# A change to a kernel

A Trainium2 kernel in raw Bass. Each change is traced through the code before it is run; then its result is given, and at the end why.

## The inputs

From the reference program:

~~~python
D_MODEL = 2048
BATCH = 1
SEQ = 256
DEPTH = 1
N_MIXERS = 2
GM_WIDTH = D_MODEL
GM_GROUPS = 8
GM_GROUP_DIM = GM_WIDTH // GM_GROUPS
GM_CHUNK = 128
NSA_HEAD_DIM = 128
NSA_HEADS = D_MODEL // NSA_HEAD_DIM
NSA_KV_HEADS = 4
NSA_GQA = NSA_HEADS // NSA_KV_HEADS
CMP_LEN = 32
CMP_STRIDE = 16
SEL_BLK = 64
SEL_TOPN = 16
SEL_LOCAL = 2
WINDOW = 512
Q_BLK = 128
FORCE = 1.0e4
NSA_Q_DIM = NSA_HEADS * NSA_HEAD_DIM
NSA_KV_DIM = NSA_KV_HEADS * NSA_HEAD_DIM
NSA_IN_DIM = NSA_Q_DIM + 6 * NSA_KV_DIM + 3 * NSA_HEADS
N_GROUPS = 4
EXP_PER_GROUP = 8
N_EXPERTS = N_GROUPS * EXP_PER_GROUP
TOP_K = 2
D_EXPERT = 512
MOE_BLK = 256
EPS = 1e-6
NEG = -1e30
kernel_name = "hybrid_gmlp_nsa_hmoe"
_drawn_inputs = setup_inputs
def setup_inputs(seed: int = 0) -> dict:
    key = jax.random.key(seed)
    keys = list(jax.random.split(key, 32))
    def nrm(shape, scale):
        return jax.random.normal(keys.pop(), shape, jnp.float32) * scale
    n_a = (DEPTH + N_MIXERS - 1) // N_MIXERS
    n_b = DEPTH // N_MIXERS
    Dh = NSA_HEAD_DIM
    return {
        "x": nrm((BATCH, SEQ, D_MODEL), 1.0),
        "norm_mix": 1.0 + nrm((DEPTH, D_MODEL), 0.02),
        "norm_ffn": 1.0 + nrm((DEPTH, D_MODEL), 0.02),
        "norm_final": 1.0 + nrm((D_MODEL,), 0.02),
        "a_w_in": nrm((n_a, D_MODEL, 2 * GM_WIDTH), D_MODEL ** -0.5),
        "a_ln_g": 1.0 + nrm((n_a, GM_WIDTH), 0.02),
        "a_ln_b": nrm((n_a, GM_WIDTH), 0.02),
        "a_w_s": nrm((n_a, GM_GROUPS, GM_CHUNK, GM_CHUNK), GM_CHUNK ** -0.5),
        "a_b_s": 1.0 + nrm((n_a, GM_GROUPS, GM_CHUNK), 0.02),
        "a_w_out": nrm((n_a, GM_WIDTH, D_MODEL), GM_WIDTH ** -0.5),
        "b_w_in": nrm((n_b, D_MODEL, NSA_IN_DIM), D_MODEL ** -0.5),
        "b_ck_pe": nrm((n_b, CMP_LEN, Dh), 0.1),
        "b_ck_w1": nrm((n_b, CMP_LEN * Dh, Dh), (CMP_LEN * Dh) ** -0.5),
        "b_ck_w2": nrm((n_b, Dh, Dh), Dh ** -0.5),
        "b_cv_pe": nrm((n_b, CMP_LEN, Dh), 0.1),
        "b_cv_w1": nrm((n_b, CMP_LEN * Dh, Dh), (CMP_LEN * Dh) ** -0.5),
        "b_cv_w2": nrm((n_b, Dh, Dh), Dh ** -0.5),
        "b_w_out": nrm((n_b, NSA_Q_DIM, D_MODEL), NSA_Q_DIM ** -0.5),
        "r_w_group": nrm((DEPTH, D_MODEL, N_GROUPS), D_MODEL ** -0.5),
        "r_b_group": nrm((DEPTH, N_GROUPS), 0.01),
        "r_w_exp": nrm((DEPTH, D_MODEL, N_EXPERTS), D_MODEL ** -0.5),
        "r_b_exp": nrm((DEPTH, N_EXPERTS), 0.01),
        "e_w_gate": nrm((DEPTH, N_EXPERTS, D_MODEL, D_EXPERT), D_MODEL ** -0.5),
        "e_w_up": nrm((DEPTH, N_EXPERTS, D_MODEL, D_EXPERT), D_MODEL ** -0.5),
        "e_w_down": nrm((DEPTH, N_EXPERTS, D_EXPERT, D_MODEL), D_EXPERT ** -0.5),
    }
def setup_inputs(seed=0):
    import zlib
    import numpy as np
    out = dict(_drawn_inputs(seed))
    spreads = {}
    factors = {'norm_final': 7.455,
     'a_ln_g': 20.812,
     'a_ln_b': 18.211,
     'a_b_s': 10.853,
     'r_b_group': 20.909,
     'r_b_exp': 16.46,
     'norm_ffn': 6.285}
    for name, (base, spread) in spreads.items():
        noise = np.random.default_rng([zlib.crc32(name.encode()), seed]).standard_normal(out[name].shape)
        drawn = base * np.exp(spread * noise) if base else spread * noise
        out[name] = jnp.asarray(drawn.astype(out[name].dtype))
    for name, factor in factors.items():
        out[name] = (out[name] * factor).astype(out[name].dtype)
    return out
~~~

## The kernel

This version passes the check below. Parts that the changes do not touch are left out, as marked.

~~~python
from contextlib import ExitStack
import concourse.bass as bass
from concourse import mybir
# ... lines 4 to 9 stand in the diff
AX_X = mybir.AxisListType.X
P = 128
EPS = 1e-6
CAP = 32
BIG = 1.0e30
def hybrid_layer(nc, x, norm_mix, norm_ffn, norm_final, w_in, ln_g, ln_b, w_s, b_s, w_out,
                 r_w_group, r_b_group, r_w_exp, r_b_exp, e_gate, e_up, e_down, out):
    _, T, D = x.shape
    NT = T // P
    KD = D // P
    NBLK = 512
    NB = D // NBLK
    GRP = w_s.shape[1]
    GD = D // GRP
    NGRP = r_w_group.shape[2]
    NEXP = r_w_exp.shape[2]
    EPG = NEXP // NGRP
    NR = NGRP + NEXP
    FE = e_gate.shape[3]
    FT = FE // P
    KC = 4
    HC = 8
    NQ = P // CAP
    MAXP = T // CAP
    NCH = 6
    NSLOT = 10
    IN_ACC = 9
    NCHUNK = NCH * NEXP
# ... lines 38 to 42 left out
    with ExitStack() as ctx:
        def sem(name):
            return ctx.enter_context(nc.semaphore(name))
        def sb(name, shape, dt=F32, stack=ctx):
            return stack.enter_context(nc.sbuf_tensor(name, shape, dt))
        slot = [sb(f"slot{i}", [P, 4096]) for i in range(5)]
        h = sb("h", [P, NT, D])
        ident = sb("ident", [P, P])
        before = sb("before", [P, P], BF16)
        ones_bf = sb("ones_bf", [P, P], BF16)
        iota_cap = sb("iota_cap", [P, CAP])
        arena = sb("arena", [P, 2944])
        def part(lo, hi, pattern=None, **sizes):
# ... lines 56 to 61 left out
        sel = part(1536, 1664, "p (a t c) -> p a t c", a=2, t=NT)
# ... lines 63 to 65 left out
        w_router = part(0, KD * NR, "p (k n) -> p k n", k=KD)
        rt = part(KD * NR, KD * NR + 10 * NT * NEXP, "p (i t e) -> p i t e", i=10, t=NT)
        square = (part(576, 1088), part(1088, 1600))
        h_T = part(1920, 2944, "p (k t) -> p k t", k=KC)
# ... lines 70 to 81 left out
        sumsq_h = sb("sumsq_h", [P, NT, NB])
        sumsq_o = sb("sumsq_o", [P, NT, NB])
        eps_col = sb("eps_col", [P, 1])
        iota_e = sb("iota_e", [P, NT, NEXP])
        mask = sb("mask", [P, NT, NEXP], BF16)
        rank_of = sb("rank_of", [P, NT, NEXP])
        weight_of = sb("weight_of", [P, NT, NEXP])
        count_f = sb("count_f", [P, NEXP])
        n_extra_i = sb("n_extra_i", [P, 1], I32)
        pass_e_i = sb("pass_e_i", [P, MAXX], I32)
# ... lines 92 to 105 stand in the diff
            ws_raw = sb("ws_raw", [P, GRP, P], F32, mixer)
            ws_T = sb("ws_T", [P, GRP, P], F32, mixer)
            xT_first = sb("xT_first", [P, 2, KD // 2, T], F32R, mixer)
            w_raw = sb("w_raw", [P, 4, 2, NBLK], F32, mixer)
            xT_second = sb("xT_second", [P, 2, KD // 2, T], F32R, mixer)
            w_hi = sb("w_hi", [P, 2, 2, NBLK], F32R, mixer)
            w_lo = sb("w_lo", [P, 2, 2, NBLK], F32R, mixer)
        slot += [sb(f"slot{i}", [P, 4096]) for i in range(5, NSLOT)]
# ... lines 114 to 117 left out
        def xT_part(part, k, n):
            half, k = (xT_first, xT_second)[k // (KD // 2)], k % (KD // 2)
            return half[:, part, k, :] if n == 1 else half[:, part, k:k + n, :]
        def xhi(k, n=1):
            return xT_part(0, k, n)
        def xlo(k, n=1):
            return xT_part(1, k, n)
        OUT = ctx.enter_context(nc.psum_tensor("scattered_out", [P, NB * NBLK], F32))
        bank = [OUT[:, i * NBLK:(i + 1) * NBLK] for i in range(4)]
        bank += [ctx.enter_context(nc.psum_tensor(f"bank{i}", [P, NBLK], F32)) for i in range(4, 8)]
# ... lines 128 to 134 stand in the diff
        TRG = GU[:, 256:512]
        O_LAST = [XE, GU, TRX, Y]
        x_in = [sem(f"x_in{q}") for q in range(NB)]
        raw_in = [sem(f"raw_in{s}") for s in range(4)]
        chunk_in = [sem(f"chunk_in{s}") for s in range(NSLOT + 1)]
        last_in = sem("last_in")
        cols_in, cols_ps, cols_done, g_rows_in = sem("cols_in"), sem("cols_ps"), sem("cols_done"), sem("g_rows_in")
        ws_in, router_in, ln_in, final_in = sem("ws_in"), sem("router_in"), sem("ln_in"), sem("final_in")
        consts, ws_masked = sem("consts"), sem("ws_masked")
        xt_ps, xt_hi, xt_lo = sem("xt_ps"), sem("xt_hi"), sem("xt_lo")
        hi_done, lo_done, w_used = sem("hi_done"), sem("lo_done"), sem("w_used")
        v_ready, u_ready, y_done = sem("v_ready"), sem("u_ready"), sem("y_done")
        ln_step, ln_done, var_done, std_done = sem("ln_step"), sem("ln_done"), sem("var_done"), sem("std_done")
        wst_ps, wst_done = sem("wst_ps"), sem("wst_done")
        sv_ps, sv_done = sem("sv_ps"), sem("sv_done")
        yt_ps, yt_hi, yt_lo = sem("yt_ps"), sem("yt_hi"), sem("yt_lo")
        sumsq_x_done, rms_x_done, rstd_x_done = sem("sumsq_x_done"), sem("rms_x_done"), sem("rstd_x_done")
        h_done, sumsq_h_done = sem("h_done"), sem("sumsq_h_done")
        ht_ps, ht_act, ht_dve = sem("ht_ps"), sem("ht_act"), sem("ht_dve")
        router_w_ready, count_f_ready = sem("router_w_ready"), sem("count_f_ready")
        ssq_h_done, rms_h_done = sem("ssq_h_done"), sem("rms_h_done")
        logits_ps, mask_done, ranks_ps, exp_in, exp_done = (
            sem("logits_ps"), sem("mask_done"), sem("ranks_ps"), sem("exp_in"), sem("exp_done"))
        r_step, extra_ready, p_step, passes_ready = sem("r_step"), sem("extra_ready"), sem("p_step"), sem("passes_ready")
        w1_done, w2_done, weights_ready = sem("w1_done"), sem("w2_done"), sem("weights_ready")
        sel_ready, scat_ready, xe_ps, xe_ready = sem("sel_ready"), sem("scat_ready"), sem("xe_ps"), sem("xe_ready")
        xeT_ps, xeT_ready, scat_ps, scatT_ready = sem("xeT_ps"), sem("xeT_ready"), sem("scat_ps"), sem("scatT_ready")
        gu_half, gu_ps, gu_ready, tr_ps = sem("gu_half"), sem("gu_ps"), sem("gu_ready"), sem("tr_ps")
# ... lines 163 to 168 stand in the diff
        x_scattered, x_add, x_iota = sem("x_scattered"), sem("x_add"), sem("x_iota")
        acc_g_done, out_ready_act = sem("acc_g_done"), sem("out_ready_act")
        ssq_o_done, ssq_o_sum, rms_o_done, rstd_o_done, out_ready, out_stored = (
            sem("ssq_o_done"), sem("ssq_o_sum"), sem("rms_o_done"), sem("rstd_o_done"), sem("out_ready"), sem("out_stored"))
        def w_in_half(col, hc):
            return w_in[0, hc * 2 * P:(hc + 1) * 2 * P, bass.ds(col, NBLK)].rearrange("(j p) n -> p j n", p=P)
        def w_out_half(col, hc):
            return w_out[0, hc * 2 * P:(hc + 1) * 2 * P, col:col + NBLK].rearrange("(j p) n -> p j n", p=P)
        def expert_chunk(i):
            e, c = i // NCH, i % NCH
            if c < 4:
                w, a = (e_gate, e_up)[c % 2], c // 2
                return w[0, e, a * D // 2:(a + 1) * D // 2, :].rearrange("(p k) n -> p k n", k=8)
            return e_down[0, e, (c - 4) * 256:(c - 3) * 256, :].rearrange("(p b) n -> p b n", b=2)
        def chunk_at(i):
            if i < IN_ACC:
                return i, 0
            if i == IN_ACC:
                return NSLOT, 0
            if i == IN_ACC + 1:
                return NSLOT - 1, 0
            n = i - (IN_ACC + 2)
            return n % NSLOT, n // NSLOT + 1
        def chunk_tile(i):
            where = (slot + [acc[:, :, :].rearrange("p t d -> p (t d)")])[chunk_at(i)[0]]
            return where[:, :].rearrange("p (k n) -> p k n", k=8 if i % NCH < 4 else 2)
# ... lines 195 to 200 stand in the diff
                n_some = eng.value_load(n_extra_i[0:1, 0:1], min_val=1, max_val=MAXX)
                with eng.Fori(0, n_some) as i:
                    body(i)
                eng.nop()
            with eng.Else():
                eng.nop()
        def gather_columns(t, j):
            half = h[:, t, (j // 2) * D // 2:(j // 2 + 1) * D // 2].rearrange("q (p k) -> q p k", k=8)
            return half[:, :, (j % 2) * KC:(j % 2 + 1) * KC]
# ... lines 210 to 213 left out
        def _(sp):
            def load_half(src, n, hc, fresh=False):
                if not fresh:
                    sp.wait_ge(lo_done, HC * n + hc - 3)
                sp.dma_start(w_raw[:, hc % 4, :, :], src).then_inc(raw_in[hc % 4], 16)
            def load_chunk(i):
                sp.dma_start(chunk_tile(i), expert_chunk(i)).then_inc(chunk_in[chunk_at(i)[0]], 16)
            for q in range(NB):
                cols = slice(q * NBLK, (q + 1) * NBLK)
                sp.dma_start(h[:, :, cols], x[0, :, cols].rearrange("(t p) d -> p t d", p=P)).then_inc(x_in[q], 16)
                load_half(w_in_half(D, q), 0, q, fresh=True)
            for n in range(2 * NB):
# ... lines 226 to 230 left out
                if n == NB + 2:
                    sp.wait_ge(ln_done, NT * NB)
# ... lines 233 to 235 left out
            for n in range(NB):
                for hc in range(HC):
                    load_half(w_out_half(n * NBLK, hc), 2 * NB + n, hc)
                if n == 0:
                    sp.wait_ge(yt_ps, KD // 2)
                    load_chunk(5)
                if n == 1:
                    load_chunk(6)
            sp.wait_ge(w_used, 3 * NB * HC - HC // 2)
            load_chunk(7)
            sp.wait_ge(lo_done, 3 * NB * HC)
            load_chunk(8)
# ... lines 248 to 254 stand in the diff
                    load_chunk(i)
                else:
                    for b in range(2):
                        sp.dma_start(chunk_tile(i)[:, b, :], expert_chunk(i)[:, b, :]
                                     ).then_inc((chunk_in[chunk_at(i)[0]], last_in)[b], 16)
            sp.wait_ge(gu_ps, NEXP - 1)
            sp.dma_start(g_final, norm_final.rearrange("(a d) -> a d", a=1).partition_broadcast(P)).then_inc(final_in, 16)
            for t in range(NT):
                for j in range(2):
                    sp.wait_ge((out_ready, out_ready_act)[j], t + 1)
                    cols = slice(j * D // 2, (j + 1) * D // 2)
                    sp.dma_start(out[0, t * P:(t + 1) * P, cols], acc[:, t, cols]).then_inc(out_stored, 16)
            sp.wait_ge(out_stored, 16 * NT * 2)
        @block.gpsimd
        def _(pool):
# ... lines 270 to 274 left out
            pool.wait_ge(lo_done, HC // 2)
            pool.dma_start(ws_raw[:, :, :], w_s[0].rearrange("g t s -> t g s")).then_inc(ws_in, 16)
            pool.dma_start(w_router[:, :, 0:NGRP], r_w_group[0].rearrange("(k p) n -> p k n", p=P)).then_inc(router_in, 16)
            pool.dma_start(w_router[:, :, NGRP:NR], r_w_exp[0].rearrange("(k p) n -> p k n", p=P)).then_inc(router_in, 16)
            pool.dma_start(b_router[:, 0:NGRP], r_b_group.partition_broadcast(P)).then_inc(router_in, 16)
            pool.dma_start(b_router[:, NGRP:NR], r_b_exp.partition_broadcast(P)).then_inc(router_in, 16)
            pool.wait_ge(lo_done, HC)
# ... lines 282 to 286 left out
            pool.memset(ones_bf[:, :], 1.0).then_inc(consts, 1)
# ... lines 288 to 293 left out
            pool.tensor_tensor(w_router[:, :, :], w_router[:, :, :], g_ffn.unsqueeze(2).to_broadcast([P, KD, NR]),
                               ALU.mult).then_inc(router_w_ready, 1)
# ... lines 296 to 299 left out
            pool.tensor_tensor(w2, w1, e21, ALU.mult).then_inc(w2_done, 1)
            pool.tensor_tensor(hot1, hot1, w1.unsqueeze(2).to_broadcast([P, NT, NEXP]), ALU.mult).then_inc(w2_done, 1)
            pool.wait_ge(w2_done, 2)
            pool.tensor_tensor(hot2, hot2, w2.unsqueeze(2).to_broadcast([P, NT, NEXP]), ALU.mult).then_inc(w2_done, 1)
            pool.wait_ge(w2_done, 3)
            pool.tensor_tensor(weight_of[:, :, :], hot1, hot2, ALU.add).then_inc(weights_ready, 1)
            steps = [1]
            def then_step(ins):
                ins.then_inc(p_step, 1)
                steps[0] += 1
                pool.wait_ge(p_step, steps[0])
# ... lines 311 to 325 left out
            for t in range(NT):
                for j in range(NB):
                    cols = slice(j * NBLK, (j + 1) * NBLK)
                    pool.wait_ge(acc_done, LAST_ADDS + NB * t + j + 1)
                    pool.tensor_tensor(h[:, t, cols], acc[:, t, cols], g_final[:, cols], ALU.mult).then_inc(acc_g_done, 1)
        IDENT_READY, ALL_CONSTS = 2, 6
        @block.scalar
        def _(act):
            act.dma_start(col_rows[0:KD, :], norm_mix.rearrange("a (k p) -> (a k) p", p=P)).then_inc(cols_in, 16)
            act.dma_start(col_rows[KD:2 * KD, :], norm_ffn.rearrange("a (k p) -> (a k) p", p=P)).then_inc(cols_in, 16)
            act.dma_start(col_rows[2 * KD:2 * KD + GRP, :], b_s[0]).then_inc(cols_in, 16)
            def hi_half(n, hc, fresh=False):
                if not fresh:
                    act.wait_ge(w_used, HC * n + hc - 1)
                act.wait_ge(raw_in[hc % 4], 16 * (2 * n + hc // 4 + 1))
                act.copy(w_hi[:, hc % 2, :, :], w_raw[:, hc % 4, :, :]).then_inc(hi_done, 1)
            def gelu_block(n, parity, dst, done):
                act.wait_ge(w_used, HC * (n + 1))
# ... lines 344 to 346 left out
            def square_x(t):
                act.activation(v[:, t, :], h[:, t, :], ACT.Square, accum_out=ssq_x[:, t:t + 1]).then_inc(sumsq_x_done, 1)
            hi_half(0, 0, fresh=True)
            act.wait_ge(cols_ps, 1)
            act.copy(cols_T[:, :], Z[0][0][:, 0:2 * KD + GRP]).then_inc(cols_done, 1)
# ... lines 352 to 415 left out
            def yT_hi(i):
                act.wait_ge(w_used, HC * (2 * NB - 1) + i + 1)
# ... lines 418 to 420 left out
            for hc in range(2, HC):
# ... lines 422 to 424 left out
            hi_half(n, 0)
            hi_half(n, 1)
            act.wait_ge(y_done, NT * 2)
            gelu_block(n - 1, 1, lambda t: u[:, 1, t, :], u_ready)
            for hc in range(2, HC):
                hi_half(n, hc)
                if hc == 2:
# ... lines 432 to 442 stand in the diff
            for b in range(NB - 1):
                n = 2 * NB + 1 + b
                for hc in range(HC):
                    hi_half(n, hc)
                    if hc == 2:
# ... lines 448 to 455 stand in the diff
            for i in range(2):
                act.wait_ge(exp_in, i + 1)
                act.activation((g_exp, e21)[i], (g_shifted, d21)[i], ACT.Exp).then_inc(exp_done, 1)
            act.activation(unused[:, 2:3], eps_col[:, :], ACT.Silu)
            def copy_xe(e):
                act.wait_ge(xe_ps, e + 1)
                if e:
                    act.wait_ge(xeT_ps, e)
                act.copy(xe, XE[:, :]).then_inc(xe_ready, 1)
            def copy_scatT(e):
# ... lines 466 to 468 left out
                act.copy(scatT[:, e % 2, :, :], XE[:, 0:NT * P].rearrange("p (a t) -> p a t", a=NT)).then_inc(scatT_ready, 1)
            def copy_gu(e):
                act.wait_ge(gu_ps, e + 1)
                act.copy(gu, GU[:, 0:256]).then_inc(gu_ready, 1)
# ... lines 473 to 476 left out
            def copy_y(e):
# ... lines 478 to 480 left out
                act.copy(y_sb, Y[:, :]).then_inc(y_ready, 1)
# ... lines 482 to 494 left out
            def extra_pass(i):
                e = act.value_load(pass_e_i[0:1, bass.ds(i, 1)], min_val=0, max_val=NEXP - 1)
                act.wait_ge(x_xe_ps, i + 1)
                act.copy(xe, XE[:, :]).then_inc(x_xe, 1)
                act.wait_ge(x_scat_ps, i + 1)
                act.copy(scatT[:, 0, :, :], XE[:, 0:NT * P].rearrange("p (a t) -> p a t", a=NT)).then_inc(x_scatT, 1)
# ... lines 501 to 506 left out
                act.wait_ge(x_used, XUSED * i + 2 * KD + 1)
                act.copy(gu, GU[:, 0:256]).then_inc(x_gu, 1)
# ... lines 509 to 511 left out
                for m in range(FT * NB):
                    f, j = m // NB, m % NB
                    act.wait_ge(x_used, XUSED * i + 2 * KD + m + 1)
# ... lines 515 to 517 left out
                act.copy(y_sb, Y[:, :]).then_inc(x_y, 1)
# ... lines 519 to 522 left out
            def square_out(t, j):
                act.wait_ge(acc_done, LAST_ADDS + NB * t + j + 1)
                act.activation(out_square[:, t * D + j * NBLK:t * D + (j + 1) * NBLK], acc[:, t, j * NBLK:(j + 1) * NBLK],
                               ACT.Square, accum_out=sumsq_o[:, t, j:j + 1]).then_inc(ssq_o_done, 1)
# ... lines 527 to 542 left out
        def _(dve):
            dve.sem_inc(x_add, 1)
            def lo_half(n, hc):
                dve.wait_ge(hi_done, HC * n + hc + 1)
                dve.tensor_tensor(w_lo[:, hc % 2, :, :], w_raw[:, hc % 4, :, :],
                                  w_hi[:, hc % 2, :, :].bitcast(F32), ALU.subtract).then_inc(lo_done, 1)
# ... lines 549 to 585 left out
            def norm_v(i):
                t, b = i % NT, i // NT
                cols = slice(b * NBLK, (b + 1) * NBLK)
                dve.scalar_tensor_tensor(out=v[:, t, cols], in0=v[:, t, cols], scalar=v_mean_var[:, t, 0:1],
                                         in1=g_ln[:, cols], op0=ALU.subtract, op1=ALU.mult).then_inc(ln_step, 1)
                dve.wait_ge(ln_step, NT * NB + 2 + i)
                dve.scalar_tensor_tensor(out=v[:, t, cols], in0=v[:, t, cols], scalar=rstd_v[:, t:t + 1],
                                         in1=b_ln[:, cols], op0=ALU.mult, op1=ALU.add).then_inc(ln_done, 1)
# ... lines 594 to 597 left out
            def gate_v(b):
                for t in range(NT):
                    dve.wait_ge(u_ready, NT * b + t + 1)
                    dve.wait_ge(sv_done, NT * (b + 1))
                    cols = slice(b * NBLK, (b + 1) * NBLK)
                    dve.tensor_tensor(v[:, t, cols], u[:, b % 2, t, :], v[:, t, cols], ALU.mult).then_inc(y_done, 1)
# ... lines 604 to 610 left out
            def yT_lo(i):
                dve.wait_ge(yt_hi, i + 1)
                dve.tensor_tensor(xlo(2 * i, 2), X[i % 4][:, :].rearrange("p (k t) -> p k t", k=2),
                                  xhi(2 * i, 2).bitcast(F32), ALU.subtract).then_inc(yt_lo, 1)
# ... lines 615 to 628 left out
            def hT_second(b):
                dve.wait_ge(ht_ps, 2 * b + 2)
                dve.tensor_copy(h_T[:, 2:4, :], X[1][:, :].rearrange("p (k t) -> p k t", k=2)
                                ).then_inc(ht_dve, 1)
            def add_x(b):
                dve.wait_ge(w_used, HC * (2 * NB + b + 1))
                for t in range(NT):
                    cols = slice(b * NBLK, (b + 1) * NBLK)
                    dve.tensor_tensor(h[:, t, cols], Z[b % 2][t][:, :], h[:, t, cols], ALU.add).then_inc(h_done, 1)
            for b in range(NB - 1):
                n = 2 * NB + 1 + b
                for hc in range(HC):
                    lo_half(n, hc)
                    if hc == 1:
# ... lines 643 to 650 stand in the diff
            steps = [0]
            def then_step(ins):
                ins.then_inc(r_step, 1)
                steps[0] += 1
                dve.wait_ge(r_step, steps[0])
            def bc(ap, n):
                return ap.unsqueeze(2).to_broadcast([P, NT, n])
            def first_of(onehot, values, best, n, scratch):
                then_step(dve.tensor_tensor(scratch, values, bc(best, n), ALU.is_equal))
                then_step(dve.scalar_tensor_tensor(out=scratch, in0=scratch, scalar=-1000.0, in1=iota_e[:, :, 0:n],
                                                   op0=ALU.mult, op1=ALU.add))
                then_step(dve.tensor_reduce(column, scratch, AX_X, ALU.min))
                then_step(dve.tensor_tensor(onehot, scratch, bc(column, n), ALU.is_equal))
            then_step(dve.reciprocal(rstd_h, rms_h))
            dve.wait_ge(consts, ALL_CONSTS)
            for t in range(NT):
                dve.wait_ge(logits_ps, t + 1)
                ins = dve.scalar_tensor_tensor(out=lg[:, t, :], in0=L[t][:, 0:NR],
                                               scalar=rstd_h[:, t:t + 1], in1=b_router[:, :],
                                               op0=ALU.mult, op1=ALU.add)
                ins.then_inc(r_step, 1)
                steps[0] += 1
# ... lines 673 to 709 stand in the diff
                    dve.wait_ge(scat_ps, e)
                for t in range(NT):
                    ins = dve.tensor_scalar(scat[:, t, :, :], iota_cap[:, :].unsqueeze(1).to_broadcast([P, NQ, CAP]),
                                            rank_of[:, t, e:e + 1], weight_of[:, t, e:e + 1], ALU.is_equal, ALU.mult)
                ins.then_inc(scat_ready, 1)
            g_of = g_rows[:, :, :].rearrange("p a (b k) -> p k (a b)", k=KC).unsqueeze(3).to_broadcast([P, KC, NQ, CAP])
            def scale_xeT(e):
                dve.wait_ge(xeT_ps, e + 1)
                dve.tensor_tensor(xeT[:, :, :, :], TRX[:, :].rearrange("p (b j c) -> p b j c", b=KC, j=NQ), g_of,
                                  ALU.mult).then_inc(xeT_ready, 1)
# ... lines 720 to 724 left out
            def add_out(e, t):
                dve.wait_ge(scattered, NT * e + t + 1)
                dve.tensor_tensor(acc[:, t, :], OUT[:, :], (acc if e else h)[:, t, :], ALU.add).then_inc(acc_done, 1)
# ... lines 728 to 760 left out
            def extra_pass(i):
# ... lines 762 to 774 left out
                dve.tensor_tensor(xeT[:, :, :, :], TRX[:, :].rearrange("p (b j c) -> p b j c", b=KC, j=NQ), g_of,
                                  ALU.mult).then_inc(x_xeT, 1)
# ... lines 777 to 780 left out
                for t in range(NT):
                    dve.wait_ge(x_scattered, NT * i + t + 1)
                    dve.tensor_tensor(acc[:, t, :], OUT[:, :], acc[:, t, :], ALU.add).then_inc(x_add, 1)
# ... lines 784 to 787 left out
            def last_add(t, j):
                dve.wait_ge(scattered, NT * (NEXP - 1) + NB * t + j + 1)
                cols = slice(j * NBLK, (j + 1) * NBLK)
                dve.tensor_tensor(acc[:, t, cols], (O, O_LAST)[t][j][:, :], acc[:, t, cols], ALU.add).then_inc(acc_done, 1)
            def scale_out(t):
                dve.wait_ge(ssq_o_done, NB * (t + 1))
                dve.tensor_reduce(ssq_o[:, t:t + 1], sumsq_o[:, t, :], AX_X, ALU.add).then_inc(ssq_o_sum, 1)
# ... lines 795 to 806 left out
        @block.tensor
        def _(pe):
            pe.wait_ge(consts, IDENT_READY)
            def transpose_x(k):
                pe.wait_ge(x_in[k * P // NBLK], 16)
                if k >= 4:
                    pe.wait_ge(xt_lo, k - 3)
# ... lines 814 to 821 stand in the diff
                        if ready is not None:
                            ready(k)
                        for t in range(NT):
                            toks = slice(t * P, (t + 1) * P)
                            for part, (a, b) in enumerate(((xhi, w_hi), (xhi, w_lo), (xlo, w_hi))):
                                ins = pe.matmul(Z[parity][t][:, :], a(k)[:, toks], b[:, hc % 2, j, :],
                                                start=(k == 0 and part == 0), stop=(k == KD - 1 and part == 2))
# ... lines 829 to 834 stand in the diff
            pe.transpose(Z[0][0][:, 0:2 * KD + GRP], col_rows[:, :], ident[0:2 * KD + GRP, 0:2 * KD + GRP]
                         ).then_inc(cols_ps, 1)
            pe.wait_ge(cols_done, 1)
            def next_x(hc):
                for k in (2 * hc + 4, 2 * hc + 5):
                    if k < KD:
                        transpose_x(k)
            column_block(0, 0, lambda k: pe.wait_ge(xt_lo, k + 1), next_x)
            column_block(1, 1)
            pe.wait_ge(ws_masked, 1)
            pe.wait_ge(xt_lo, KD)
# ... lines 846 to 866 left out
            def transpose_y(i):
# ... lines 868 to 870 left out
                else:
                    pe.wait_ge(yt_lo, i - 3)
# ... lines 873 to 879 left out
            def transpose_h(b):
                pe.wait_ge(h_done, NT * (b + 1))
                pe.wait_ge(yt_lo, KD // 2)
                if b:
                    pe.wait_ge(ht_act, b)
                    pe.wait_ge(ht_dve, b)
                for i in range(2):
                    for j in range(2):
                        k = 4 * b + 2 * i + j
                        for t in range(NT):
                            ins = pe.transpose(X[i][:, j * T + t * P:j * T + (t + 1) * P],
                                               h[:, t, k * P:(k + 1) * P], ident[:, :])
                    ins.then_inc(ht_ps, 1)
            def logits(b):
                if b == 0:
                    pe.wait_ge(router_w_ready, 1)
                pe.wait_ge(ht_act, b + 1)
                pe.wait_ge(ht_dve, b + 1)
                for t in range(NT):
                    for k in range(4 * b, 4 * b + 4):
                        ins = pe.matmul(L[t][:, 0:NR], h_T[:, k - 4 * b, t * P:(t + 1) * P], w_router[:, k, :],
                                        start=(k == 0), stop=(k == KD - 1))
                    if b == NB - 1:
                        ins.then_inc(logits_ps, 1)
            for b in range(NB):
                def midway(hc):
                    if b == 0 and hc in (1, 2):
                        transpose_y(HC - 2 + hc - 1)
                    if b and hc == 3:
                        transpose_h(b - 1)
                    if b and hc == 6:
                        logits(b - 1)
                if b < 2:
# ... lines 913 to 933 stand in the diff
                ins.then_inc(xe_ps, 1)
            def transpose_xe(e):
                pe.wait_ge(xe_ready, e + 1)
                if e:
                    pe.wait_ge(xeT_ready, e)
                for b in range(KC):
                    ins = pe.transpose(TRX[:, b * P:(b + 1) * P], xe.rearrange("p (c k) -> p k c", k=KC)[:, b, :],
                                       ident[:, :])
# ... lines 942 to 946 left out
            def gate_up(e):
                pe.wait_ge(xeT_ready, e + 1)
                if e:
                    pe.wait_ge(hT_ready, e)
                for a in range(2):
                    tiles = [chunk_tile(NCH * e + 2 * a), chunk_tile(NCH * e + 2 * a + 1)]
                    wait_chunk(pe, NCH * e + 2 * a)
                    wait_chunk(pe, NCH * e + 2 * a + 1)
                    for k in range(8):
                        for c in range(NQ):
# ... lines 957 to 962 stand in the diff
                for b in range(2):
                    ins = pe.transpose(TRG[:, b * P:(b + 1) * P], gu.rearrange("p (c b) -> p b c", b=2)[:, b, :],
                                       ident[:, :])
                ins.then_inc(tr_ps, 1)
            def down(e):
                pe.wait_ge(hT_ready, e + 1)
                if e:
                    pe.wait_ge(y_ready, e)
                for c in range(2):
                    i = NCH * e + 4 + c
# ... lines 973 to 1086 left out
~~~

## The check

Each version is built for the chip and then run in the instruction-level simulator with its race detector on. The run must end, and the outputs must be finite and agree with the reference within bounds. A version can fail by a data race, a semaphore race, a deadlock, NaN or inf, wrong values, a read of memory that it has not written, or a refusal by the build. The simulator fills memory that was never written with NaN and refuses most reads of bytes that still belong to an earlier tile.

## Change 1, to the kernel above

~~~diff
--- before.py
+++ after.py
@@ -4,6 +4,7 @@
 F32 = mybir.dt.float32
 F32R = mybir.dt.float32r
 I32 = mybir.dt.int32
+U32 = mybir.dt.uint32
 BF16 = mybir.dt.bfloat16
 ALU = mybir.AluOpType
 ACT = mybir.ActivationFunctionType
@@ -92,14 +93,16 @@
         pass_rank = sb("pass_rank", [P, MAXX])
         pass_t = sb("pass_t", [P, MAXX])
         lg = sb("lg", [P, NT, NR])
-        rc = sb("rc", [P, 9, NT])
+        rc = sb("rc", [P, 7, NT])
         rx = sb("rx", [P, 4, NEXP])
         rstd_x, rms_x, ssq_x, rstd_v, std_v = (rows[:, i, :] for i in range(5))
         rstd_h, rms_h, ssq_h, rstd_o, rms_o, ssq_o = (rows[:, i, :] for i in range(5, 11))
-        (g_max, g_sum, m1, m2, d21, e21, w1, w2, column) = (rc[:, i, :] for i in range(9))
+        (g_max, g_sum, d21, e21, w1, w2, column) = (rc[:, i, :] for i in range(7))
         group_hot, g_shifted, g_exp, g_scratch = (rt[:, i, :, 0:NGRP] for i in range(4))
-        masked, masked2, hot1, hot2, off, e_scratch = (rt[:, i, :, :] for i in range(4, 10))
+        masked, hot1, hot2, off = (rt[:, i, :, :] for i in range(4, 8))
         iota_pass = sb("iota_pass", [P, CAP])
+        top = sb("top", [P, NT, 8])
+        top_at = sb("top_at", [P, NT, 8], U32)
         with ExitStack() as mixer:
             v = sb("v", [P, NT, D], F32, mixer)
             u = sb("u", [P, 2, NT, NBLK], F32, mixer)
@@ -128,7 +131,7 @@
         Z = [[bank[0], bank[1]], [bank[2], bank[3]]]
         X = bank[4:8]
         L = bank[6:8]
-        R = bank[4]
+        R = bank[7]
         COUNTS = slice(128, 128 + NEXP)
         O = bank[0:4]
         XE, GU, TRX, Y = bank[4], bank[5], bank[6], bank[7]
@@ -163,6 +166,8 @@
         silu_ready, hT_ready = sem("silu_ready"), sem("hT_ready")
         y_half, y_ps, y_ready = sem("y_half"), sem("y_ps"), sem("y_ready")
         scattered, acc_done = sem("scattered"), sem("acc_done")
+        z_first, sel_first, gu_quarter = sem("z_first"), sem("sel_first"), sem("gu_quarter")
+        first_part = [sem(f"first_part{i}") for i in range(2)]
         x_sel, x_xe_ps, x_xe, x_xeT_ps, x_xeT = sem("x_sel"), sem("x_xe_ps"), sem("x_xe"), sem("x_xeT_ps"), sem("x_xeT")
         x_scat_ps, x_scatT, x_in_piece, x_used = sem("x_scat_ps"), sem("x_scatT"), sem("x_in_piece"), sem("x_used")
         x_gu, x_tr_ps, x_silu, x_hT, x_y = sem("x_gu"), sem("x_tr_ps"), sem("x_silu"), sem("x_hT"), sem("x_y")
@@ -195,6 +200,8 @@
         def wait_chunk(pe, i):
             s, before_it = chunk_at(i)
             pe.wait_ge(chunk_in[s], 16 * (before_it + 1))
+            if i in (IN_ACC + 2, IN_ACC + 3):
+                pe.wait_ge(first_part[i - IN_ACC - 2], 16)
         def extra_passes(eng, body):
             n = eng.value_load(n_extra_i[0:1, 0:1], min_val=0, max_val=MAXX)
             with eng.If(n > 0):
@@ -248,7 +255,17 @@
             sp.wait_ge(w_used, 3 * NB * HC)
             load_chunk(9)
             load_chunk(10)
-            for i in range(IN_ACC + 2, NCHUNK):
+            sp.wait_ge(gu_quarter, 1)
+            for i in (IN_ACC + 2, IN_ACC + 3):
+                half = 1 if i % NCH >= 4 else 4
+                sp.dma_start(chunk_tile(i)[:, 0:half, :], expert_chunk(i)[:, 0:half, :]
+                             ).then_inc(first_part[i - IN_ACC - 2], 16)
+            sp.wait_ge(gu_half, 1)
+            for i in (IN_ACC + 2, IN_ACC + 3):
+                half = 1 if i % NCH >= 4 else 4
+                sp.dma_start(chunk_tile(i)[:, half:2 * half, :], expert_chunk(i)[:, half:2 * half, :]
+                             ).then_inc(chunk_in[chunk_at(i)[0]], 16)
+            for i in range(IN_ACC + 4, NCHUNK):
                 e, c = divmod(i - NSLOT - (1 if i < IN_ACC + 1 + NSLOT else 0), NCH)
                 sp.wait_ge((gu_half, gu_half, gu_ps, gu_ps, y_half, y_ps)[c], e + 1)
                 if i < NCHUNK - 1:
@@ -432,11 +449,13 @@
                     act.activation(unused[:, 0:1], eps_col[:, :], ACT.Sqrt)
                 if hc in (3, 4):
                     yT_hi(HC - 2 + hc - 3)
+            def sumsq_h_of(t, b):
+                act.wait_ge(h_done, NT * b + t + 1)
+                act.activation(square[t], h[:, t, b * NBLK:(b + 1) * NBLK], ACT.Square,
+                               accum_out=sumsq_h[:, t, b:b + 1]).then_inc(sumsq_h_done, 1)
             def sumsq_block(b):
                 for t in range(NT):
-                    act.wait_ge(h_done, NT * b + t + 1)
-                    act.activation(square[t], h[:, t, b * NBLK:(b + 1) * NBLK], ACT.Square,
-                                   accum_out=sumsq_h[:, t, b:b + 1]).then_inc(sumsq_h_done, 1)
+                    sumsq_h_of(t, b)
             def hT_first(b):
                 act.wait_ge(ht_ps, 2 * b + 1)
                 act.copy(h_T[:, 0:2, :], X[0][:, :].rearrange("p (k t) -> p k t", k=2)).then_inc(ht_act, 1)
@@ -448,8 +467,10 @@
                         sumsq_block(b)
                     if hc == 5:
                         hT_first(b)
-            sumsq_block(NB - 1)
-            hT_first(NB - 1)
+            sumsq_h_of(0, NB - 1)
+            act.wait_ge(ht_ps, 2 * (NB - 1) + 1)
+            act.copy(h_T[:, :, 0:P], X[0][:, :].rearrange("p (k t) -> p k t", k=KC)).then_inc(ht_act, 1)
+            sumsq_h_of(1, NB - 1)
             act.wait_ge(ssq_h_done, 1)
             act.activation(rms_h, ssq_h, ACT.Sqrt, scale=1.0 / D, bias=eps_col[:, :]).then_inc(rms_h_done, 1)
             act.activation(unused[:, 1:2], eps_col[:, :], ACT.Exp)
@@ -643,8 +664,15 @@
                         add_x(b)
                     if hc == 5:
                         hT_second(b)
-            add_x(NB - 1)
-            hT_second(NB - 1)
+            for t in range(NT):
+                cols = slice((NB - 1) * NBLK, NB * NBLK)
+                if t == 0:
+                    dve.wait_ge(z_first, 1)
+                else:
+                    dve.wait_ge(w_used, 3 * NB * HC)
+                dve.tensor_tensor(h[:, t, cols], Z[(NB - 1) % 2][t][:, :], h[:, t, cols], ALU.add).then_inc(h_done, 1)
+            dve.wait_ge(ht_ps, 2 * NB)
+            dve.tensor_copy(h_T[:, :, P:2 * P], X[1][:, :].rearrange("p (k t) -> p k t", k=KC)).then_inc(ht_dve, 1)
             dve.wait_ge(sumsq_h_done, NT * NB)
             dve.tensor_reduce(ssq_h, sumsq_h[:, :, :], AX_X, ALU.add).then_inc(ssq_h_done, 1)
             dve.wait_ge(rms_h_done, 1)
@@ -673,37 +701,51 @@
             dve.wait_ge(r_step, steps[0])
             lg_g, lg_e = lg[:, :, 0:NGRP], lg[:, :, NGRP:NR]
             then_step(dve.tensor_reduce(g_max, lg_g, AX_X, ALU.max))
-            dve.tensor_tensor(g_shifted, lg_g, bc(g_max, NGRP), ALU.subtract).then_inc(exp_in, 1)
             first_of(group_hot, lg_g, g_max, NGRP, g_scratch)
             then_step(dve.tensor_scalar(group_hot, group_hot, BIG, -BIG, ALU.mult, ALU.add))
             then_step(dve.tensor_tensor(masked.rearrange("p a (g e) -> p a g e", g=NGRP),
                                         lg_e.rearrange("p a (g e) -> p a g e", g=NGRP),
                                         group_hot.unsqueeze(3).to_broadcast([P, NT, NGRP, EPG]), ALU.add))
-            then_step(dve.tensor_reduce(m1, masked, AX_X, ALU.max))
-            first_of(hot1, masked, m1, NEXP, e_scratch)
-            then_step(dve.scalar_tensor_tensor(out=masked2, in0=hot1, scalar=-2 * BIG, in1=masked,
-                                               op0=ALU.mult, op1=ALU.add))
-            then_step(dve.tensor_reduce(m2, masked2, AX_X, ALU.max))
-            dve.tensor_tensor(d21, m2, m1, ALU.subtract).then_inc(exp_in, 1)
-            first_of(hot2, masked2, m2, NEXP, e_scratch)
+            for t in range(NT):
+                dve.max(top[:, t, :], masked[:, t, :]).then_inc(r_step, 1)
+            for t in range(NT):
+                dve.wait_ge(r_step, steps[0] + t + 1)
+                dve.max_index(top_at[:, t, :], top[:, t, :], masked[:, t, :]).then_inc(r_step, 1)
+            steps[0] += 2 * NT
+            dve.wait_ge(r_step, steps[0])
+            for i, hot in enumerate((hot1, hot2)):
+                dve.tensor_tensor(hot, iota_e[:, :, :], top_at[:, :, i:i + 1].to_broadcast([P, NT, NEXP]), ALU.is_equal
+                                  ).then_inc(r_step, 1)
+            steps[0] += 2
+            dve.wait_ge(r_step, steps[0])
             dve.tensor_tensor(mask[:, :, :], hot1, hot2, ALU.add).then_inc(mask_done, 1)
+            dve.wait_ge(mask_done, 1)
+            dve.tensor_scalar(off, mask[:, :, :], -1000.0, 1000.0, ALU.mult, ALU.add).then_inc(r_step, 1)
+            dve.tensor_tensor(g_shifted, lg_g, bc(g_max, NGRP), ALU.subtract).then_inc(exp_in, 1)
+            dve.tensor_tensor(d21, top[:, :, 1], top[:, :, 0], ALU.subtract).then_inc(exp_in, 1)
+            steps[0] += 1
+            dve.wait_ge(r_step, steps[0])
+            dve.wait_ge(ranks_ps, 1)
+            then_step(dve.tensor_tensor(rank_of[:, :, :], off, R[:, 0:NT * NEXP].rearrange("p (a e) -> p a e", a=NT),
+                                        ALU.add))
+            def select_tokens(e):
+                for t in range(NT):
+                    ins = dve.tensor_scalar(sel[:, e % 2, t, :], iota_cap[:, :], rank_of[:, t, e:e + 1],
+                                            rstd_h[:, t:t + 1], ALU.is_equal, ALU.mult)
+                    if e == 0 and t == 0:
+                        ins.then_inc(sel_first, 1)
+                ins.then_inc(sel_ready, 1)
+            select_tokens(0)
             dve.wait_ge(exp_done, 2)
             then_step(dve.tensor_reduce(g_sum, g_exp, AX_X, ALU.add))
             then_step(dve.scalar_tensor_tensor(out=w1, in0=e21, scalar=1.0, in1=g_sum, op0=ALU.add, op1=ALU.mult))
             dve.reciprocal(w1, w1).then_inc(w1_done, 1)
-            dve.wait_ge(mask_done, 1)
-            then_step(dve.tensor_scalar(off, mask[:, :, :], -1000.0, 1000.0, ALU.mult, ALU.add))
-            dve.wait_ge(ranks_ps, 1)
             dve.tensor_copy(count_f[:, :], R[:, COUNTS]).then_inc(count_f_ready, 1)
-            then_step(dve.tensor_tensor(rank_of[:, :, :], off, R[:, 0:NT * NEXP].rearrange("p (a e) -> p a e", a=NT),
-                                        ALU.add))
             def choose(e):
                 if e > 1:
                     dve.wait_ge(xe_ps, e - 1)
-                for t in range(NT):
-                    ins = dve.tensor_scalar(sel[:, e % 2, t, :], iota_cap[:, :], rank_of[:, t, e:e + 1],
-                                            rstd_h[:, t:t + 1], ALU.is_equal, ALU.mult)
-                ins.then_inc(sel_ready, 1)
+                if e:
+                    select_tokens(e)
                 if e == 0:
                     dve.wait_ge(weights_ready, 1)
                 else:
@@ -814,8 +856,19 @@
                 for t in range(NT):
                     ins = pe.transpose(X[k % 4][:, t * P:(t + 1) * P], h[:, t, k * P:(k + 1) * P], ident[:, :])
                 ins.then_inc(xt_ps, 1)
-            def column_block(n, parity, ready=None, midway=None):
-                for hc in range(HC):
+            def split_matmuls(n, parity):
+                hc = HC - 1
+                pe.wait_ge(lo_done, HC * n + hc + 1)
+                for t in range(NT):
+                    toks = slice(t * P, (t + 1) * P)
+                    for j in range(2):
+                        k = 2 * hc + j
+                        for part, (a, b) in enumerate(((xhi, w_hi), (xhi, w_lo), (xlo, w_hi))):
+                            ins = pe.matmul(Z[parity][t][:, :], a(k)[:, toks], b[:, hc % 2, j, :],
+                                            start=False, stop=(k == KD - 1 and part == 2))
+                    ins.then_inc((z_first, w_used)[t], 1)
+            def column_block(n, parity, ready=None, midway=None, last=False):
+                for hc in range(HC - 1 if last else HC):
                     pe.wait_ge(lo_done, HC * n + hc + 1)
                     for j in range(2):
                         k = 2 * hc + j
@@ -829,6 +882,8 @@
                     ins.then_inc(w_used, 1)
                     if midway is not None:
                         midway(hc)
+                if last:
+                    split_matmuls(n, parity)
             for k in range(4):
                 transpose_x(k)
             pe.wait_ge(cols_in, 16 * 3)
@@ -913,21 +968,44 @@
                     pe.wait_ge(u_ready, NT * (b + 3))
                 else:
                     pe.wait_ge(h_done, NT * (b - 1))
-                column_block(2 * NB + b, b % 2, (lambda k: pe.wait_ge(yt_lo, k // 2 + 1)) if b == 0 else None, midway)
-            transpose_h(NB - 1)
-            logits(NB - 1)
+                column_block(2 * NB + b, b % 2, (lambda k: pe.wait_ge(yt_lo, k // 2 + 1)) if b == 0 else None, midway,
+                             last=(b == NB - 1))
+            def keep_busy(n):
+                for _ in range(n):
+                    pe.matmul(Z[0][0][:, :].rearrange("p (a n) -> p a n", a=NB), ones_bf[:, :],
+                              before[:, :].unsqueeze(1).to_broadcast([P, NB, P]), start=True, stop=True)
             pe.wait_ge(consts, ALL_CONSTS)
+            pe.wait_ge(ht_act, NB - 1)
+            pe.wait_ge(ht_dve, NB - 1)
+            for t in range(NT):
+                pe.wait_ge(h_done, NT * (NB - 1) + t + 1)
+                for k in range(KC):
+                    ins = pe.transpose(X[t][:, k * P:(k + 1) * P],
+                                       h[:, t, ((NB - 1) * KC + k) * P:((NB - 1) * KC + k + 1) * P], ident[:, :])
+                ins.then_inc(ht_ps, 1)
+            for t in range(NT):
+                pe.wait_ge((ht_act, ht_dve)[t], NB)
+                for k in range(KC):
+                    ins = pe.matmul(L[t][:, 0:NR], h_T[:, k, t * P:(t + 1) * P], w_router[:, (NB - 1) * KC + k, :],
+                                    start=False, stop=(k == KC - 1))
+                ins.then_inc(logits_ps, 1)
+            keep_busy(14)
             pe.wait_ge(mask_done, 1)
             pe.matmul(R[:, 0:NEXP], before[:, :], mask[:, 0, :], start=True, stop=True)
             pe.matmul(R[:, NEXP:2 * NEXP], ones_bf[:, :], mask[:, 0, :], start=True, stop=False)
             pe.matmul(R[:, NEXP:2 * NEXP], before[:, :], mask[:, 1, :], start=False, stop=True)
             pe.matmul(R[:, COUNTS], ones_bf[:, :], mask[:, 0, :], start=True, stop=False)
             pe.matmul(R[:, COUNTS], ones_bf[:, :], mask[:, 1, :], start=False, stop=True).then_inc(ranks_ps, 1)
+            keep_busy(3)
             def gather(e):
-                pe.wait_ge(sel_ready, e + 1)
-                if e:
+                if e == 0:
+                    pe.wait_ge(sel_first, 1)
+                else:
+                    pe.wait_ge(sel_ready, e + 1)
                     pe.wait_ge(scatT_ready, e)
                 for t in range(NT):
+                    if e == 0 and t == 1:
+                        pe.wait_ge(sel_ready, 1)
                     for j in range(NB):
                         ins = pe.matmul(XE[j * CAP:(j + 1) * CAP, :], sel[:, e % 2, t, :], gather_columns(t, j),
                                         start=(t == 0), stop=(t == NT - 1))
@@ -957,6 +1035,8 @@
                             ins = pe.matmul(GU[c * CAP:(c + 1) * CAP, 0:256], xeT[:, k % KC, 2 * a + k // KC, :],
                                             tiles[c // 2][:, k, (c % 2) * 256:(c % 2 + 1) * 256],
                                             start=(a == 0 and k == 0), stop=(a == 1 and k == 7))
+                        if e == 0 and a == 0 and k == 3:
+                            ins.then_inc(gu_quarter, 1)
                     ins.then_inc((gu_half, gu_ps)[a], 1)
             def transpose_gu(e):
                 pe.wait_ge(gu_ready, e + 1)
~~~

### Trace

1. The diff, hunk by hunk.
   - `U32` is added.
   - `rc` shrinks from 9 to 7 rows. `m1`, `m2`, `masked2` and `e_scratch` go, and `hot1, hot2, off` become `rt` rows 5..7. `top` (fp32) and `top_at` (uint32), both [128,2,8], are added.
   - `R` moves from bank 4 to bank 7.
   - Five semaphores are added: `z_first`, `sel_first`, `gu_quarter` and two `first_part`.
   - `wait_chunk` gains a wait for chunks 11 and 12, and SP loads those two in halves.
   - ACT and DVE split the last block's add, squares and `h_T` copy by token tile.
   - DVE routing uses max / max_index, and `select_tokens(0)` moves earlier.
   - PE gains `split_matmuls`, per-tile transposes and logits, `keep_busy`, and an earlier `gather(0)`.
   - `gate_up` increments `gu_quarter`.

2. New buffers. `top` and `top_at` take 64 bytes each per partition and `rc` loses 16. Growth is 112 bytes, and the full total cannot be formed from the printed lines. No printed line still reads `m1`, `m2`, `masked2` or `e_scratch`.

3. `split_matmuls`, n = 11, parity 1.
   - `column_block(last=True)` runs hc 0..6, giving 7 `w_used` increments. The split part gives one more, after t=1, so `w_used` ends at 96 as before. `z_first` goes to 1 after t=0.
   - Every matmul is `start=False` onto bank 2 or 3, whose bits k=0 set. All six per tile still run (k = 14, 15).
   - The skipped `midway(7)` did nothing: for b=3 only hc 3 and 6 act.
   - DVE reads bank 2 after `z_first` while PE writes bank 3, so the banks differ.
   - SP's wait for 96 still follows the last reader of `w_hi`, `w_lo` and `xT_second`, because PE matmuls complete in program order.

4. Transposes of the last block.
   - `ht_ps` stands at 6 after `transpose_h(0..2)`. Tile 0 brings 7 and tile 1 brings 8. ACT waits `2 * (NB - 1) + 1` = 7 and DVE waits `2 * NB` = 8, both matching.
   - X[0] and X[1] are banks 4 and 5. Their earlier readers are covered by `pe.wait_ge(ht_act, NB - 1)` and the `ht_dve` twin.
   - Does the ACT write of `h_T[:, :, 0:P]` overtake PE's `logits(2)` reads? Those matmuls precede the transposes in PE order, and ACT waits on the transpose's increment. Ordered.
   - `h_done` is 6 after three blocks; PE waits 7, then 8. DVE issues both adds before it waits on `ht_ps`, so there is no cycle. ACT's first square needs only 7.

5. Logits.
   - t=0 waits `ht_act` 4 and reads columns 0..127; t=1 waits `ht_dve` 4 and reads 128..255. DVE's late write covers only the second range.
   - `start=False` needs bits left by `logits(0)`, which started banks 6 and 7 at k=0. Nothing since then starts a group there: the new transposes use banks 4 and 5, and `keep_busy` comes after.
   - `logits_ps` reaches 1 and then 2, as DVE expects.
   - Waiting ALL_CONSTS before the transposes is new. The pool's remaining constant lines are left out. The printed pool order shows nothing that needs this block's results.

6. `keep_busy` writes bank 0 with `start=True`.
   - Bank 0 last held block b=2, read by `add_x(2)`. PE's `transpose_h(2)` waited `h_done` 6 during b=3. Free.
   - Later `OUT` matmuls are on PE too, so they follow in order.
   - Operands are bf16 [128,128] and a zero-stride moving view of 512 columns; the output is 512 fp32, one bank. `ones_bf` and `before` are covered by `consts`.

7. `R` on bank 7 is also `L[1]`, so could the first rank matmul clear logits still being read? DVE waits for both `lg` writes on `r_step` long before `mask_done`, and PE waits `mask_done`. That read is over.
   - The next writer of bank 7 after `count_f` reads it is `down(0)` through `Y`. It follows `gate_up(0)`, which waits `xeT_ready` 1. That increment comes from `scale_xeT(0)`, behind the `count_f` copy in DVE's FIFO.
   - Early `gather(0)` writes bank 4, no longer the rank bank. Its last reader, ACT's `h_T` copy, was awaited through `ht_act` 4.

8. Top-2. `group_hot` becomes 0 or -1e30, so `masked` holds eight real logits and 24 values near -1e30. The eight maxima are exactly the chosen group, in descending order.
   - With r_step at S, the maxes make S+1 and S+2. `max_index` 0 waits S+1 and `max_index` 1 waits S+2, then `steps` rises by 4 and is awaited. Could S+2 be reached by max 0 plus index 0? VectorE is a strict FIFO and max 1 precedes index 0, so it cannot.
   - The equality of fp32 `iota_e` with uint32 indices converts to fp32, exact below 2^24 by the Trainium skill's VectorE page. The fill of `iota_e` is left out; the old min-and-match use fits plain indices 0..31.
   - `hot1` and `hot2` add two increments, awaited before `mask`. `off` waits `mask_done`. `d21` reads `top` columns 1 and 0, which is m2 - m1 as before.

9. Moved exponentials. `g_shifted` and `d21` increment `exp_in` to 1 and 2 in DVE order, and ACT waits in that order. DVE blocks on `ranks_ps`, which needs only `mask_done`, and then on `exp_done`; neither depends on later DVE work. Pool's in-place `hot1` multiply reads `w1`, which comes after `mask` in DVE order. Its guarding wait is in lines left out.

10. Early `sel`. `rank_of` is a `then_step`, so it is complete before `select_tokens(0)`.
   - `sel` lies at arena 1536..1663. `square[1]` is 1088..1599 and overlaps it, but DVE waited `sumsq_h_done` 8 earlier. `rt` ends at 1216 and `h_T` starts at 1920.
   - PE takes t=0 after `sel_first`, and at t=1 waits `sel_ready` 1. `choose(0)` no longer repeats the selection, so `sel_ready` still totals one per expert.

11. Split loads. Chunk 11 maps to slot 0, generation 1; chunk 12 to slot 1, generation 1. Old contents are chunks 0 and 1, read in `gate_up(0)`, a=0.
   - 11 % 6 = 5, so the tile is [128,2,2048] and half = 1: floats 0..2047. Chunk 12 is [128,8,512] with half 4: also floats 0..2047. Old k=0..3 occupies exactly those floats in both slots.
   - `gu_quarter` sits on the last matmul of k=3, after the c loop, covering both tiles. The second halves wait `gu_half` 1.
   - Can PE pass on only one half? `chunk_in` must reach 32, from the second half, and `first_part` 16, from the first; each has its own semaphore.
   - Chunk 12 reaches PE through a printed `wait_chunk`. Chunk 11 is used in `down(1)`, whose wait line is left out.
   - The loop from 13 gives divmod(2, 6) = (0, 2), `gu_ps` 1, unchanged. Chunk 21 reuses slot 0 only after `y_ps` 2.

12. Weighing. No printed line leaves a race, miscount or cycle. The riskiest new access is the rank accumulation on bank 7, beside `L[1]` and `Y`. It is closed by `pe.wait_ge(mask_done, 1)` before it and `pe.wait_ge(xeT_ready, e + 1)` after it. Residual doubt lies in the hidden wait for chunk 11 and the builder's acceptance of the max_index and broadcast operands. The forecast is a pass.

Verdict before the run: it passes the check (chance of passing: 84 in 100).

### Result

The version passed the check.

## Why change 1 passed

A near version produced NaN or inf:

~~~text
NonfiniteError: h has 136 nan elements, 0.20751953125%
~~~

From that version to this one:

~~~diff
--- before.py
+++ after.py
@@ -132,5 +132,5 @@
         X = bank[4:8]
         L = bank[6:8]
-        R = bank[4]
+        R = bank[7]
         COUNTS = slice(128, 128 + NEXP)
         O = bank[0:4]
@@ -973,5 +973,6 @@
             def keep_busy(n):
                 for _ in range(n):
-                    pe.matmul(Z[0][0][:, :], ones_bf[:, :], h[:, 0, 0:NBLK // 2].bitcast(BF16), start=True, stop=True)
+                    pe.matmul(Z[0][0][:, :].rearrange("p (a n) -> p a n", a=NB), ones_bf[:, :],
+                              before[:, :].unsqueeze(1).to_broadcast([P, NB, P]), start=True, stop=True)
             pe.wait_ge(consts, ALL_CONSTS)
             pe.wait_ge(ht_act, NB - 1)
~~~

The easiest place to break was the operand of `keep_busy`, whose product is never used. Its matmuls exist only to occupy TensorE, yet the simulator still checks what they read.

The near version streamed `h[:, 0, 0:NBLK // 2].bitcast(BF16)`. That view takes 256 fp32 values per partition as 512 bf16 values, 65,536 elements over 128 partitions. The message's 136 NaN are 0.20751953125% of exactly 65,536. Half of those elements are low mantissa halves of fp32 numbers. If their bits are close to uniform, about 1 in 256 has an all-ones exponent: 32,768 / 256 = 128, nearly all NaN, close to 136. So `h` was finite as fp32 and became NaN only through the view. The other line that differs, `R = bank[7]`, only places the rank sums and changes nothing that `keep_busy` reads.

The passing version streams `before[:, :].unsqueeze(1).to_broadcast([P, NB, P])`, a tile declared BF16 and repeated four times to 512 columns. `pe.wait_ge(consts, ALL_CONSTS)` stands before the first call; the fill of `before` is left out. The output stays in `Z[0][0]`, one bank, whose earlier reader is covered by the `h_done` wait in `transpose_h`.

The rule comes from the message: a NaN in a matmul operand as read fails the run, even in a product that is thrown away. What a chip would do with the near version was not run.

The trace in hindsight. The forecast was right. Step 6 decided it: it found both `keep_busy` operands bf16, 512 columns in one bank, written before `consts` and aimed at a free bank. It did not ask whether the streamed values are finite, which is what the near version broke.



Steps 5, 8, 9 and 11 each named a left-out line: the constants, the fill of `iota_e`, Pool's guarding wait and the wait for chunk 11. The pass settles for the simulator that these hold and that the max_index and broadcast operands are accepted.

To carry over. When a filler matmul is added to keep TensorE busy, check that its operands are finite in the dtype in which they are read: a bitcast of fp32 data to bf16 turns mantissa bits into exponents, and the check sees NaN although the result is discarded.
